# Layer-norm reciprocal square root rewritten, and the residual halves of the first feed-forward weight group deferred and moved from GpSimd to VectorE

A Trainium2 kernel in Tile, reviewed for correctness before it was run.

## The reference

~~~python
import math
import jax, jax.numpy as jnp
from jax import lax
import numpy as np
D_MODEL = 2048
BATCH = 1
SEQ = 256
DEPTH = 1
HEAD_DIM = 128
N_HEADS_A = 8
D_A = N_HEADS_A * HEAD_DIM
DILATION_PATTERNS = ((128, 1), (512, 4), (2048, 16))
N_BUCKETS = 32
MAX_DISTANCE = 2048
CHUNK = 128
N_GROUPS_B = 8
D_GROUP_B = 128
D_B = N_GROUPS_B * D_GROUP_B
D_FF = 4 * D_MODEL
D_IN = 3 * D_A + 2 * D_B + 2 * D_MODEL
SPLITS = tuple(np.cumsum([D_A, D_A, D_A, D_B, D_B, D_MODEL]).tolist())
ALPHA = (2 * DEPTH) ** 0.25
BETA = (8 * DEPTH) ** -0.25
LN_EPS = 1e-5
NEG_INF = -1e30
kernel_name = "hybrid_dilated_attn_gmlp_block"
def layer_norm(x, gain, bias):
    xf = x.astype(jnp.float32)
    mean = jnp.mean(xf, axis=-1, keepdims=True)
    var = jnp.mean(jnp.square(xf - mean), axis=-1, keepdims=True)
    y = (xf - mean) * lax.rsqrt(var + LN_EPS) * gain.astype(jnp.float32) + bias.astype(jnp.float32)
    return y.astype(x.dtype)
def t5_causal_bucket(n):
    max_exact = N_BUCKETS // 2
    nf = jnp.maximum(n, 1).astype(jnp.float32)
    large = max_exact + (jnp.log(nf / max_exact) / math.log(MAX_DISTANCE / max_exact)
                         * (N_BUCKETS - max_exact)).astype(jnp.int32)
    large = jnp.minimum(large, N_BUCKETS - 1)
    return jnp.where(n < max_exact, n, large)
def dilated_window_attention(q, k, v, rel_bias, window, dilation):
    B, S, H, Dh = q.shape
    nb = window // dilation
    L = S // dilation
    nblk = -(-L // nb)
    Lp = nblk * nb
    def to_sub(t):
        t = t.reshape(B, L, dilation, H, Dh).transpose(0, 2, 1, 3, 4)
        t = jnp.pad(t, ((0, 0), (0, 0), (0, Lp - L), (0, 0), (0, 0)))
        return t.reshape(B, dilation, nblk, nb, H, Dh)
    def with_prev(t):
        prev = jnp.concatenate([jnp.zeros_like(t[:, :, :1]), t[:, :, :-1]], axis=2)
        return jnp.concatenate([prev, t], axis=3)
    qs = to_sub(q)
    kw = with_prev(to_sub(k))
    vw = with_prev(to_sub(v))
    scores = jnp.einsum('brnqhd,brnkhd->brnhqk', qs, kw).astype(jnp.float32) * (HEAD_DIM ** -0.5)
    qi = jnp.arange(nb)[:, None]
    kj = jnp.arange(2 * nb)[None, :]
    steps = nb + qi - kj
    band = (steps >= 0) & (steps <= nb)
    blk = jnp.arange(nblk)[:, None, None]
    key_ok = (blk * nb + kj[None] - nb) >= 0
    mask = band[None] & key_ok
    bucket = t5_causal_bucket(jnp.clip(steps, 0, nb) * dilation)
    bias = jnp.transpose(rel_bias[bucket].astype(jnp.float32), (2, 0, 1))
    scores = jnp.where(mask[None, None, :, None], scores + bias[None, None, None], NEG_INF)
    m = jnp.max(scores, axis=-1, keepdims=True)
    p = jnp.exp(scores - m)
    den = jnp.sum(p, axis=-1, keepdims=True)
    out = jnp.einsum('brnhqk,brnkhd->brnqhd', p, vw.astype(jnp.float32))
    den_t = jnp.transpose(den[..., 0], (0, 1, 2, 4, 3))
    out = out / den_t[..., None]
    lse = jnp.transpose(m[..., 0], (0, 1, 2, 4, 3)) + jnp.log(den_t)
    def from_sub(t):
        rest = t.shape[5:]
        t = t.reshape((B, dilation, Lp, H) + rest)[:, :, :L]
        t = jnp.moveaxis(t, 1, 2)
        return t.reshape((B, S, H) + rest)
    return from_sub(out), from_sub(lse)
def token_mixers(x, w_in, rel_bias, ln_v_gain, ln_v_bias, w_spatial, b_spatial,
                 w_proj_a, w_proj_b, w_out):
    B, S, _ = x.shape
    proj = jnp.einsum('bsd,de->bse', x, w_in)
    q, k, v, u, vb, ga, gb = jnp.split(proj, SPLITS, axis=-1)
    q = q.reshape(B, S, N_HEADS_A, HEAD_DIM)
    k = k.reshape(B, S, N_HEADS_A, HEAD_DIM)
    v = v.reshape(B, S, N_HEADS_A, HEAD_DIM)
    outs, lses = [], []
    for window, dilation in DILATION_PATTERNS:
        o, l = dilated_window_attention(q, k, v, rel_bias, window, dilation)
        outs.append(o)
        lses.append(l)
    mix_w = jax.nn.softmax(jnp.stack(lses, axis=0), axis=0)
    attn = jnp.sum(mix_w[..., None] * jnp.stack(outs, axis=0), axis=0)
    attn = attn.astype(x.dtype).reshape(B, S, D_A)
    u = jax.nn.gelu(u)
    vb = layer_norm(jax.nn.gelu(vb), ln_v_gain, ln_v_bias)
    nc = S // CHUNK
    vr = vb.reshape(B, nc, CHUNK, N_GROUPS_B, D_GROUP_B)
    causal = jnp.tril(jnp.ones((CHUNK, CHUNK), dtype=bool))
    ws = jnp.where(causal[None], w_spatial, 0.0).astype(vr.dtype)
    z = jnp.einsum('gij,bcjgd->bcigd', ws, vr) + jnp.transpose(b_spatial)[None, None, :, :, None]
    gmlp = (u.reshape(B, nc, CHUNK, N_GROUPS_B, D_GROUP_B) * z).reshape(B, S, D_B)
    y_a = jnp.einsum('bse,ed->bsd', attn, w_proj_a)
    y_b = jnp.einsum('bse,ed->bsd', gmlp, w_proj_b)
    merged = jax.nn.sigmoid(ga) * y_a + jax.nn.sigmoid(gb) * y_b
    return jnp.einsum('bsd,de->bse', merged, w_out)
def squared_relu_mlp(h, w_ff1, b_ff1, w_ff2, b_ff2):
    a = jnp.square(jax.nn.relu(jnp.einsum('bsd,df->bsf', h, w_ff1) + b_ff1))
    return jnp.einsum('bsf,fd->bsd', a, w_ff2) + b_ff2
def setup_inputs(seed: int = 0) -> dict:
    key = jax.random.key(seed)
    ks = jax.random.split(key, 20)
    nrm = jax.random.normal
    f32 = jnp.float32
    x = nrm(ks[0], (BATCH, SEQ, D_MODEL), f32)
    col_scale = jnp.concatenate([
        jnp.ones((2 * D_A,), f32),
        BETA * jnp.ones((D_A,), f32),
        jnp.ones((2 * D_B + 2 * D_MODEL,), f32)]) * (D_MODEL ** -0.5)
    w_in = nrm(ks[1], (DEPTH, D_MODEL, D_IN), f32) * col_scale
    rel_bias = 0.1 * nrm(ks[2], (N_BUCKETS, N_HEADS_A), f32)
    ln_v_gain = 1.0 + 0.01 * nrm(ks[3], (DEPTH, D_B), f32)
    ln_v_bias = 0.01 * nrm(ks[4], (DEPTH, D_B), f32)
    w_spatial = nrm(ks[5], (DEPTH, N_GROUPS_B, CHUNK, CHUNK), f32) * (CHUNK ** -0.5)
    b_spatial = 1.0 + 0.01 * nrm(ks[6], (DEPTH, N_GROUPS_B, CHUNK), f32)
    w_proj_a = nrm(ks[7], (DEPTH, D_A, D_MODEL), f32) * (D_A ** -0.5) * BETA
    w_proj_b = nrm(ks[8], (DEPTH, D_B, D_MODEL), f32) * (D_B ** -0.5) * BETA
    w_out = nrm(ks[9], (DEPTH, D_MODEL, D_MODEL), f32) * (D_MODEL ** -0.5) * BETA
    ln1_gain = 1.0 + 0.01 * nrm(ks[10], (DEPTH, D_MODEL), f32)
    ln1_bias = 0.01 * nrm(ks[11], (DEPTH, D_MODEL), f32)
    w_ff1 = nrm(ks[12], (DEPTH, D_MODEL, D_FF), f32) * (D_MODEL ** -0.5) * BETA
    b_ff1 = 0.01 * nrm(ks[13], (DEPTH, D_FF), f32)
    w_ff2 = nrm(ks[14], (DEPTH, D_FF, D_MODEL), f32) * (D_FF ** -0.5) * BETA
    b_ff2 = 0.01 * nrm(ks[15], (DEPTH, D_MODEL), f32)
    ln2_gain = 1.0 + 0.01 * nrm(ks[16], (DEPTH, D_MODEL), f32)
    ln2_bias = 0.01 * nrm(ks[17], (DEPTH, D_MODEL), f32)
    return {"x": x, "w_in": w_in, "rel_bias": rel_bias, "ln_v_gain": ln_v_gain,
            "ln_v_bias": ln_v_bias, "w_spatial": w_spatial, "b_spatial": b_spatial,
            "w_proj_a": w_proj_a, "w_proj_b": w_proj_b, "w_out": w_out,
            "ln1_gain": ln1_gain, "ln1_bias": ln1_bias, "w_ff1": w_ff1, "b_ff1": b_ff1,
            "w_ff2": w_ff2, "b_ff2": b_ff2, "ln2_gain": ln2_gain, "ln2_bias": ln2_bias}
def reference(x, w_in, rel_bias, ln_v_gain, ln_v_bias, w_spatial, b_spatial,
              w_proj_a, w_proj_b, w_out, ln1_gain, ln1_bias, w_ff1, b_ff1,
              w_ff2, b_ff2, ln2_gain, ln2_bias):
    h = x
    for layer in range(DEPTH):
        mix = token_mixers(h, w_in[layer], rel_bias, ln_v_gain[layer], ln_v_bias[layer],
                           w_spatial[layer], b_spatial[layer], w_proj_a[layer],
                           w_proj_b[layer], w_out[layer])
        h = layer_norm(ALPHA * h + mix, ln1_gain[layer], ln1_bias[layer])
        ff = squared_relu_mlp(h, w_ff1[layer], b_ff1[layer], w_ff2[layer], b_ff2[layer])
        h = layer_norm(ALPHA * h + ff, ln2_gain[layer], ln2_bias[layer])
    return h
_first_inputs = setup_inputs
def setup_inputs(seed=0):
    import zlib
    import numpy as np
    out = dict(_first_inputs(seed))
    spreads = {}
    factors = {'rel_bias': 200.0,
     'ln_v_gain': 200.0,
     'ln_v_bias': 200.0,
     'b_spatial': 200.0,
     'ln1_gain': 148.31,
     'ln1_bias': 149.97,
     'b_ff1': 88.874,
     'b_ff2': 200.0,
     'ln2_gain': 195.594,
     'ln2_bias': 190.496,
     'w_proj_a': 6.112}
    for name, (base, spread) in spreads.items():
        noise = np.random.default_rng([zlib.crc32(name.encode()), seed]).standard_normal(out[name].shape)
        drawn = base * np.exp(spread * noise) if base else spread * noise
        out[name] = __import__('jax').numpy.asarray(drawn.astype(out[name].dtype))
    for name, factor in factors.items():
        out[name] = (out[name] * factor).astype(out[name].dtype)
    return out
_narrow_inputs = setup_inputs
def setup_inputs(seed=0):
    out = dict(_narrow_inputs(seed))
    wider = {'ln_v_gain': 10.56,
     'ln_v_bias': 10.43,
     'b_spatial': 6.78,
     'ln1_gain': 5.58,
     'ln1_bias': 5.58,
     'b_ff1': 5.54,
     'b_ff2': 12.0,
     'ln2_gain': 6.53,
     'ln2_bias': 6.53}
    for name, times in wider.items():
        mean = out[name].mean()
        out[name] = (mean + times * (out[name] - mean)).astype(out[name].dtype)
    return out
_drawn_inputs = setup_inputs
def setup_inputs(seed=0):
    import zlib
    import numpy as np
    out = dict(_drawn_inputs(seed))
    spreads = {}
    factors = {'b_ff2': 8.0}
    for name, (base, spread) in spreads.items():
        noise = np.random.default_rng([zlib.crc32(name.encode()), seed]).standard_normal(out[name].shape)
        drawn = base * np.exp(spread * noise) if base else spread * noise
        out[name] = __import__('jax').numpy.asarray(drawn.astype(out[name].dtype))
    for name, factor in factors.items():
        out[name] = (out[name] * factor).astype(out[name].dtype)
    return out
~~~

## The kernel before

This version passed the check below.

~~~python
import math
from contextlib import ExitStack
import numpy as np
import concourse.bass as bass
import concourse.tile as tile
from concourse import mybir
from concourse.masks import make_identity
from concourse._compat import with_exitstack
F32 = mybir.dt.float32
F32R = mybir.dt.float32r
I32 = mybir.dt.int32
AF = mybir.ActivationFunctionType
ALU = mybir.AluOpType
AX = mybir.AxisListType
P = 128
S = 256
NT = S // P
D = 2048
H = 8
DH = 128
DA = H * DH
G = 8
DB = G * 128
FF = 4 * D
CW = 512
KC = 4
KH = 2
NRAW = 3
RING = tuple(f"R{i}" for i in range(6))
LOOK = len(RING) - 1
NCT = CW // P
NBUCKET = 32
MAXDIST = 2048
ALPHA = 2.0 ** 0.25
EPS = 1e-5
NEG = -1e30
SCALE = DH ** -0.5
PATTERNS = ((128, 1), (512, 4), (2048, 16))
MAGIC = 0x5F3759DF
def shape_constants():
    m = np.arange(384)
    n = 255 - m
    nf = np.maximum(n, 1).astype(np.float32)
    ex = NBUCKET // 2
    large = ex + (np.log(nf / np.float32(ex)) / np.float32(math.log(MAXDIST / ex))
                  * np.float32(NBUCKET - ex)).astype(np.int32)
    bucket = np.where(n < ex, np.maximum(n, 0), np.minimum(large, NBUCKET - 1))
    def count(k):
        return sum(((k >= 0) & (k % d == 0) & (k <= w)).astype(np.float32) for w, d in PATTERNS)
    oh = np.zeros((P, 384), np.float32)
    oh[bucket, m] = 1.0
    oh[NBUCKET] = np.where(count(n) > 0, 0.0, NEG)
    mult = count(128 + np.arange(P)[:, None] - np.arange(256)[None, :])
    return oh, mult.astype(np.float32)
@with_exitstack
def block_kernel(ctx: ExitStack, tc: tile.TileContext, xT, x, w_in, rel_bias, lnv_g, lnv_b, wsT, b_sp,
                 w_pa, w_pb, w_out, ln1_g, ln1_b, ln1_gT, ln1_bT, w_ff1, b_ff1, w_ff2, b_ff2, ln2_g, ln2_b,
                 c_oh, c_mult, out):
    nc = tc.nc
    big = ctx.enter_context(tc.tile_pool(name="big", bufs=1))
    raws = ctx.enter_context(tc.tile_pool(name="raws", bufs=NRAW))
    work = ctx.enter_context(tc.tile_pool(name="work", bufs=2))
    small = ctx.enter_context(tc.tile_pool(name="small", bufs=2))
    dram = ctx.enter_context(tc.tile_pool(name="dram", bufs=1, space=bass.MemoryType.DRAM))
    ps = ctx.enter_context(tc.tile_pool(name="ps", bufs=6, space=bass.MemoryType.PSUM))
    psx = ctx.enter_context(tc.tile_pool(name="psx", bufs=2, space=bass.MemoryType.PSUM))
    ctx.enter_context(tc.manual_schedule())
    def f32(ap):
        return ap.bitcast(F32)
    def bcast(src, n, off=0):
        return bass.AP(tensor=src.tensor, offset=src.offset + off, ap=[[0, P], [1, n]])
    def hilo(hi, lo, src):
        nc.scalar.activation(hi, src, AF.Copy)
        nc.vector.tensor_tensor(lo, src, f32(hi), op=ALU.subtract)
    chunks, pieces, steps = [], [], []
    raw_t, load_with, split_with, load_post = {}, {}, {}, {}
    free = []
    state = dict(split=0)
    class Group:
        def __init__(self, src, col, nk, act, mode, evac, row=0, tags=(), sub=None, after=None):
            self.src, self.col, self.nk, self.act, self.mode, self.evac = src, col, nk, act, mode, evac
            self.row, self.tags, self.sub, self.after = row, tags, sub or nc.vector, after
            self.p = {}
    def add_pieces(g, sizes=None, cs=None):
        out = []
        for c in cs or range(g.nk // KC):
            r0 = g.row + c * KC * P
            chunks.append(g.src[r0:r0 + KC * P, g.col:g.col + CW].rearrange("(k p) n -> p k n", p=P))
            k0 = 0
            for n in (sizes or {}).get(c, (KH,) * (KC // KH)):
                out.append(len(pieces))
                pieces.append(dict(g=g, chunk=len(chunks) - 1, k0=k0, k=c * KC + k0, n=n, last=k0 + n == KC, uses=0))
                k0 += n
        return out
    def add_step(piece, part, first=False, last=False):
        pieces[piece]["uses"] += 1
        steps.append((piece, part, first, last))
        return len(steps) - 1
    def add_group(g, sizes=None):
        hs = add_pieces(g, sizes)
        for h in hs:
            add_step(h, "all", h == hs[0], h == hs[-1])
    def issue_load(j):
        if j >= len(chunks):
            return
        raw_t[j] = raws.tile([P, KC, CW], F32, name="raw")
        parts = [(h["k0"], h["n"]) for h in pieces if h["chunk"] == j] if j == 0 else [(0, KC)]
        for k0, n in parts:
            nc.sync.dma_start(raw_t[j][:, k0:k0 + n, :], chunks[j][:, k0:k0 + n, :])
            if j in load_with:
                load_with[j](k0, n)
    def emit_splits():
        while state["split"] < len(pieces):
            h = pieces[state["split"]]
            tags = h["g"].tags
            tag = next((t for t in free if t in tags), None) or next((t for t in free if t in RING), None)
            if tag is None:
                return
            free.remove(tag)
            if h["chunk"] in split_with:
                split_with[h["chunk"]](h["k0"], h["n"])
            n = h["n"]
            t = big.tile([P, 2, KH, CW], F32R, name="w2", tag=tag)
            h["tag"], h["hi"], h["lo"] = tag, t[:, 0, :n, :], t[:, 1, :n, :]
            sl = raw_t[h["chunk"]][:, h["k0"]:h["k0"] + n, :]
            if h["g"].sub is nc.gpsimd:
                nc.vector.tensor_copy(h["hi"], sl)
            else:
                nc.scalar.activation(h["hi"], sl, AF.Copy)
            h["g"].sub.tensor_tensor(h["lo"], sl, f32(h["hi"]), op=ALU.subtract)
            state["split"] += 1
            if h["last"]:
                issue_load(h["chunk"] + NRAW)
                for f in load_post.pop(h["chunk"], []):
                    f()
    def bank(g, i):
        if i not in g.p:
            g.p[i] = ps.tile([P, CW], F32, name="mm")
        return g.p[i]
    def run_step(s):
        piece, part, first, last = steps[s]
        h = pieces[piece]
        g, n, k0 = h["g"], h["n"], h["k"]
        hi, lo = h["hi"], h["lo"]
        if g.mode == "as":
            toks = range(NT) if part == "all" else [part]
            for i in toks:
                t, cs = (i[0], slice(i[1] * S, (i[1] + 1) * S)) if isinstance(i, tuple) else (i, slice(0, CW))
                p = bank(g, i)[:, cs]
                for kk in range(n):
                    av = g.act(k0 + kk)
                    ah, al = av[:, t * P:(t + 1) * P], av[:, S + t * P:S + (t + 1) * P]
                    nc.tensor.matmul(p, ah, hi[:, kk, cs], start=first and kk == 0, stop=False)
                    nc.tensor.matmul(p, ah, lo[:, kk, cs], start=False, stop=False)
                    nc.tensor.matmul(p, al, hi[:, kk, cs], start=False, stop=last and kk == n - 1)
        else:
            toks = {"lo01": (0, 1), "lo23": (2, 3)}.get(part, range(NCT))
            for ot in toks:
                p = bank(g, ot)
                ws_ = slice(ot * P, (ot + 1) * P)
                for kk in range(n):
                    av = g.act(k0 + kk)
                    st, en = first and kk == 0, last and kk == n - 1
                    if part == "all":
                        nc.tensor.matmul(p, hi[:, kk, ws_], av, start=st, stop=False)
                    if part in ("all", "lo01", "lo23"):
                        nc.tensor.matmul(p[:, :S], lo[:, kk, ws_], av[:, :S], start=False, stop=en)
                    if part in (0, 1):
                        ts = slice(part * P, (part + 1) * P)
                        nc.tensor.matmul(p.rearrange("p (a t) -> p a t", a=2)[:, :, ts], hi[:, kk, ws_],
                                         av.rearrange("p (a t) -> p a t", a=2)[:, :, ts], start=st, stop=False)
        h["uses"] -= 1
        if h["uses"] == 0:
            free.append(h["tag"])
        if last:
            for i in toks:
                g.evac(i, g.p.pop(i))
            if g.after and not g.p:
                g.after()
    later, rounds = [], []
    def halves(p, bias=None):
        t = work.tile([P, S], F32, name="half", tag="half", bufs=3)
        if bias is None:
            nc.scalar.activation(t, p[:, S:], AF.Copy)
        else:
            nc.scalar.activation(t, p[:, S:], AF.Identity, bias=bias)
        s = work.tile([P, S], F32, name="sum", tag="sum", bufs=7)
        nc.vector.tensor_tensor(s, p[:, :S], t, op=ALU.add)
        return s
    def quads(name, tags):
        return [big.tile([P, 4, 2 * S], F32R, name=f"{name}{i}", tag=t) for i, t in enumerate(tags)]
    xs = quads("xs", [f"S1{i}" for i in range(4)])
    qT = big.tile([P, H, S], F32, name="qT", tag="A0")
    kT = big.tile([P, H, S], F32, name="kT", tag="A1")
    vN = big.tile([P, NT, DA], F32, name="vN", tag="A2")
    Bt = big.tile([P, H, S], F32, name="Bt", tag="A3")
    attnT = quads("attnT", ["A4", "A5"])
    vb = big.tile([P, NT, DB], F32, name="vb", tag="S5")
    lnv = big.tile([P, 2, DB], F32, name="lnv", tag="S6")
    wb = big.tile([P, 2, G, P], F32, name="wb", tag="W")
    ws, bsp = wb[:, 0], wb[:, 1]
    mult = big.tile([P, S], F32, name="mult")
    ident = big.tile([P, P], F32, name="ident")
    bff1 = big.tile([P, FF // P], F32, name="bff1")
    gb1 = big.tile([P, 2, D // P], F32, name="gb1")
    tiles = {}
    def bias_rows():
        rb = work.tile([P, P], F32, name="rb", tag="pt")
        oh = work.tile([P, 384], F32, name="oh", tag="e")
        nc.gpsimd.memset(rb, 0.0)
        nc.gpsimd.memset(rb[NBUCKET:NBUCKET + 1, :H], 1.0)
        nc.sync.dma_start(rb[:NBUCKET, :H], rel_bias)
        nc.sync.dma_start(oh, c_oh)
        tiles["rb"], tiles["oh"] = rb, oh
    def bias_toeplitz():
        pr = psx.tile([P, CW], F32, name="aux")
        nc.tensor.matmul(pr[:, :384], tiles["rb"], tiles["oh"], start=True, stop=True)
        rows = work.tile([H, 384], F32, name="rows", tag="s")
        nc.scalar.activation(rows, pr[:H, :384], AF.Copy)
        scr = dram.tile([H, P, 384], F32, name="scr")
        nc.gpsimd.dma_start(scr, rows[:, None, :].to_broadcast([H, P, 384]))
        base = scr[:, :, :]
        nc.gpsimd.dma_start(Bt, bass.AP(tensor=base.tensor, offset=base.offset + P - 1,
                                        ap=[[383, P], [P * 384, H], [1, S]]))
    att = {}
    def attn_scores(h):
        p = psx.tile([P, CW], F32, name="aux")
        nc.tensor.matmul(p[:, :P], qT[:, h, :P], kT[:, h, :P], start=True, stop=True)
        nc.tensor.matmul(p[:, P:P + S], qT[:, h, P:], kT[:, h, :], start=True, stop=True)
        s = work.tile([P, P + S], F32, name="s", tag="s")
        ng = small.tile([P, NT], F32, name="ng")
        den = small.tile([P, NT], F32, name="den")
        for t, (sl, bt) in enumerate(((slice(0, P), Bt[:, h, P:]), (slice(P, P + S), Bt[:, h, :]))):
            nc.vector.scalar_tensor_tensor(s[:, sl], p[:, sl], SCALE, bt, op0=ALU.mult, op1=ALU.add)
            nc.vector.tensor_reduce(ng[:, t:t + 1], s[:, sl], axis=AX.X, op=ALU.max, negate=True)
        e = work.tile([P, P + S], F32, name="e", tag="e")
        for t, (sl, mu) in enumerate(((slice(0, P), mult[:, P:]), (slice(P, P + S), mult))):
            nc.scalar.activation(e[:, sl], s[:, sl], AF.Exp, bias=ng[:, t:t + 1])
            nc.vector.scalar_tensor_tensor(s[:, sl], e[:, sl], 1.0, mu, op0=ALU.mult, op1=ALU.mult,
                                           accum_out=den[:, t:t + 1])
        rec = small.tile([P, NT], F32, name="rec")
        nc.vector.reciprocal(rec, den)
        for t, sl in enumerate((slice(0, P), slice(P, P + S))):
            nc.vector.tensor_scalar(e[:, sl], s[:, sl], rec[:, t:t + 1], None, op0=ALU.mult)
        att[h] = e
    def attn_transpose(h):
        e = att[h]
        p = psx.tile([P, CW], F32, name="aux")
        for c in range(3):
            nc.tensor.transpose(p[:, c * P:(c + 1) * P], e[:, c * P:(c + 1) * P], ident)
        pt = work.tile([P, P + S], F32, name="pt", tag="pt")
        nc.scalar.activation(pt, p[:, :P + S], AF.Copy)
        att[h] = pt
    def attn_values(h):
        pt = att.pop(h)
        p = psx.tile([P, CW], F32, name="aux")
        nc.tensor.matmul(p[:, :S], vN[:, 0, h * DH:(h + 1) * DH], pt[:, :S], start=True, stop=False)
        nc.tensor.matmul(p[:, P:S], vN[:, 1, h * DH:(h + 1) * DH], pt[:, S:], start=False, stop=True)
        d = attnT[h // 4][:, h % 4, :]
        hilo(d[:, :S], d[:, S:], p[:, :S])
    def rsqrt(var, n):
        v = small.tile([P, n], F32, name="rv")
        hv = small.tile([P, n], F32, name="rh")
        y = small.tile([P, n], F32, name="ry")
        t = small.tile([P, n], F32, name="rt")
        nc.vector.tensor_scalar(v, var, EPS, None, op0=ALU.add)
        nc.vector.tensor_scalar(y.bitcast(I32), v.bitcast(I32), 1, None, op0=ALU.arith_shift_right)
        nc.vector.tensor_scalar(hv, v, -0.5, None, op0=ALU.mult)
        nc.vector.tensor_scalar(y.bitcast(I32), y.bitcast(I32), -1.0, float(MAGIC), op0=ALU.mult, op1=ALU.add)
        for _ in range(3):
            if n == 1:
                nc.vector.scalar_tensor_tensor(t, y, hv, y, op0=ALU.mult, op1=ALU.mult)
            else:
                nc.vector.tensor_tensor(t, y, y, op=ALU.mult)
                nc.vector.tensor_tensor(t, t, hv, op=ALU.mult)
            nc.vector.scalar_tensor_tensor(y, t, 1.5, y, op0=ALU.add, op1=ALU.mult)
        return y
    def ln_stats(t):
        mv = small.tile([P, 2], F32, name="mv", bufs=4)
        nc.vector.bn_aggr(mv, tiles["st"][:, t, :, :].rearrange("p a b -> p (a b)"))
        tiles["mv", t], tiles["r", t] = mv, rsqrt(mv[:, 1:2], 1)
    def ln_v_stats():
        st = tiles["vst"]
        mv = small.tile([P, NT, 2], F32, name="mvv")
        for t in range(NT):
            nc.vector.bn_aggr(mv[:, t, :], st[:, t, :, :].rearrange("p a b -> p (a b)"))
        tiles["vmv"], tiles["vr"] = mv, rsqrt(mv[:, :, 1], NT)
    def ln_v(t, c):
        mv, r = tiles["vmv"], tiles["vr"]
        sl = slice(c * CW, (c + 1) * CW)
        nc.vector.scalar_tensor_tensor(vb[:, t, sl], vb[:, t, sl], mv[:, t, 0:1], lnv[:, 0, sl],
                                       op0=ALU.subtract, op1=ALU.mult)
        nc.vector.scalar_tensor_tensor(vb[:, t, sl], vb[:, t, sl], r[:, t:t + 1], lnv[:, 1, sl],
                                       op0=ALU.mult, op1=ALU.add)
    def gmlp(g):
        uT = tiles["uT"]
        if g == 0:
            tiles["gmlpT"] = quads("gmlpT", ["S40", "S41"])
        p = psx.tile([P, CW], F32, name="aux")
        for c in range(NT):
            nc.tensor.matmul(p[:, c * P:(c + 1) * P], vb[:, c, g * P:(g + 1) * P], ws[:, g, :],
                             start=True, stop=True)
        z = work.tile([P, NT, P], F32, name="z", tag="half", bufs=3)
        nc.vector.tensor_tensor(z, p[:, :S].rearrange("p (c i) -> p c i", c=NT),
                                bsp[:, g:g + 1, :].to_broadcast([P, NT, P]), op=ALU.add)
        zz = work.tile([P, S], F32, name="zz", tag="sum", bufs=7)
        nc.vector.tensor_tensor(zz, z.rearrange("p c i -> p (c i)"), uT[:, g, :], op=ALU.mult)
        d = tiles["gmlpT"][g // 4][:, g % 4, :]
        rounds.append((hilo, d[:, :S], d[:, S:], zz))
    def ev_qk(dst, base):
        def ev(ot, p):
            t = work.tile([P, S], F32, name="half", tag="half", bufs=3)
            nc.scalar.activation(t, p[:, S:], AF.Copy)
            nc.vector.tensor_tensor(dst[:, base + ot, :], p[:, :S], t, op=ALU.add)
        return ev
    def ev_v(base):
        def ev(ot, p):
            nc.scalar.activation(vN[:, ot, base:base + CW], p, AF.Copy)
        return ev
    def ev_vb(c):
        def ev(ot, p):
            if c == 0 and ot == 0:
                tiles["vst"] = small.tile([P, NT, 2, 6], F32, name="vst", bufs=1)
            d = vb[:, ot, c * CW:(c + 1) * CW]
            nc.scalar.activation(d, p, AF.Gelu_apprx_tanh)
            nc.vector.bn_stats(tiles["vst"][:, ot, c, :], d)
        return ev
    def ev_u(base):
        def fin(ot, s):
            if base + ot == 0:
                tiles["uT"] = big.tile([P, G, S], F32, name="uT", tag="S6")
            nc.scalar.activation(tiles["uT"][:, base + ot, :], s, AF.Gelu_apprx_tanh)
        def ev(ot, p):
            later.append((fin, ot, halves(p)))
        return ev
    def ev_gate(w, g):
        def fin(ot, s):
            if w == 0 and ot == 0:
                tiles["G", g] = big.tile([P, 2, NCT, S], F32, name="gate", tag=f"A{g}")
            nc.scalar.activation(tiles["G", g][:, w, ot, :], s, AF.Sigmoid)
        def ev(ot, p):
            later.append((fin, ot, halves(p)))
        return ev
    def ev_ya(g):
        def fin(ot, s):
            gt = tiles["G", g]
            nc.vector.tensor_tensor(gt[:, 0, ot, :], gt[:, 0, ot, :], s, op=ALU.mult)
        def ev(ot, p):
            later.append((fin, ot, halves(p)))
        return ev
    def ev_yb(g):
        def fin(ot, s):
            if g == 0 and ot == 0:
                tiles["merged"] = quads("merged", [f"S1{i}" for i in range(4)])
            gt, d = tiles["G", g], tiles["merged"][g][:, ot, :]
            nc.vector.tensor_tensor(s, s, gt[:, 1, ot, :], op=ALU.mult)
            nc.vector.tensor_tensor(s, s, gt[:, 0, ot, :], op=ALU.add)
            rounds.append((hilo, d[:, :S], d[:, S:], s))
        def ev(ot, p):
            later.append((fin, ot, halves(p)))
        return ev
    def start_residual():
        for t in range(NT):
            tiles["y", t] = big.tile([P, D], F32, name="y", tag=f"S4{t}")
            nc.gpsimd.dma_start(tiles["y", t], x[t * P:(t + 1) * P, :])
        tiles["st"] = small.tile([P, NT, 4, 6], F32, name="st")
    def ev_out(c):
        def ev(t, p):
            y = tiles["y", t][:, c * CW:(c + 1) * CW]
            nc.vector.scalar_tensor_tensor(y, y, ALPHA, p, op0=ALU.mult, op1=ALU.add)
            nc.vector.bn_stats(tiles["st"][:, t, c, :], y)
            if c == 3:
                ln_stats(t)
                normalise(t, 0)
        return ev
    def normalise(t, c):
        z = tiles["y", t][:, c * CW:(c + 1) * CW]
        if c == 0:
            nc.vector.tensor_scalar(z, z, tiles["mv", t][:, 0:1], tiles["r", t], op0=ALU.subtract, op1=ALU.mult)
            neg = tiles["neg", t] = small.tile([P, 1], F32, name="neg")
            nc.vector.scalar_tensor_tensor(neg, tiles["mv", t][:, 0:1], -1.0, tiles["r", t], op0=ALU.mult, op1=ALU.mult)
        else:
            nc.scalar.activation(z, z, AF.Identity, bias=tiles["neg", t], scale=tiles["r", t])
    def ln1_part(t, c):
        if t == 0 and c == 0:
            tiles["hT"] = quads("hT", ["S5", "A4", "A5", "W"])
        p = psx.tile([P, CW], F32, name="aux")
        for kk in range(4):
            k = c * 4 + kk
            nc.tensor.transpose(p[:, kk * P:(kk + 1) * P], tiles["y", t][:, k * P:(k + 1) * P], ident)
        if c < 3:
            normalise(t, c + 1)
        for e in range(2):
            hf = work.tile([P, 2, P], F32, name="hf", tag="se"[e])
            for kk in range(2):
                k = c * 4 + 2 * e + kk
                src, gn, bn = p[:, (2 * e + kk) * P:(2 * e + kk + 1) * P], gb1[:, 0, k:k + 1], gb1[:, 1, k:k + 1]
                if e:
                    nc.vector.tensor_scalar(hf[:, kk, :], src, gn, bn, op0=ALU.mult, op1=ALU.add)
                else:
                    nc.scalar.activation(hf[:, kk, :], src, AF.Identity, bias=bn, scale=gn)
            d = tiles["hT"][c][:, 2 * e:2 * e + 2, :]
            hi, lo = d[:, :, t * P:(t + 1) * P], d[:, :, S + t * P:S + (t + 1) * P]
            if e:
                nc.vector.tensor_copy(hi, hf)
            else:
                nc.scalar.activation(hi, hf, AF.Copy)
            nc.vector.tensor_tensor(lo, hf, f32(hi), op=ALU.subtract)
    def load_wide(key, src, tag):
        tiles[key] = big.tile([P, D], F32, name="wide", tag=tag)
        nc.gpsimd.dma_start(tiles[key], bcast(src, D))
    def residual2(c, part):
        sl = slice(c * CW, (c + 1) * CW)
        bb = tiles["b_ff2"][:, sl]
        if part == 0:
            nc.vector.scalar_tensor_tensor(bb, tiles["ln1_b"][:, sl], ALPHA, bb, op0=ALU.mult, op1=ALU.add)
        else:
            y = tiles["y", part - 1][:, sl]
            nc.vector.scalar_tensor_tensor(y, y, ALPHA, tiles["ln1_g"][:, sl], op0=ALU.mult, op1=ALU.mult)
            nc.vector.tensor_tensor(y, y, bb, op=ALU.add)
    def ev_ff1(f):
        def fin(ot, s):
            if ot == 0:
                tiles["a", f] = big.tile([P, NCT, 2 * S], F32R, name="a", tag=f"A{f % 4}")
            a = tiles["a", f]
            q = work.tile([P, S], F32, name="sq", tag="sum", bufs=7)
            nc.vector.scalar_tensor_tensor(q, s, 0.0, s, op0=ALU.max, op1=ALU.mult)
            rounds.append((hilo, a[:, ot, :S], a[:, ot, S:], q))
        def ev(ot, p):
            k = f * NCT + ot
            later.append((fin, ot, halves(p, bff1[:, k:k + 1])))
        return ev
    NB = FF // 1024
    def ev_ff2(blk, c):
        def ev(i, p):
            t, half = i if isinstance(i, tuple) else (i, None)
            y = tiles["y", t][:, c * CW:(c + 1) * CW]
            if blk == NB - 1 and c == 0:
                tiles["st2", t] = small.tile([P, 8, 6], F32, name="st2")
            if half is None:
                nc.vector.tensor_tensor(y, y, p, op=ALU.add)
            else:
                ys = y[:, half * S:(half + 1) * S]
                nc.vector.tensor_tensor(ys, ys, p[:, half * S:(half + 1) * S], op=ALU.add)
            if blk == NB - 1:
                for e in range(2) if half is None else (half,):
                    nc.vector.bn_stats(tiles["st2", t][:, 2 * c + e, :], y[:, e * S:(e + 1) * S])
                if c == 3 and half in (None, 1):
                    ln2(t)
        return ev
    def ln2(t):
        gn, bn, y = tiles["ln2_g"], tiles["ln2_b"], tiles["y", t]
        cs = [slice(c * CW, (c + 1) * CW) for c in range(4)]
        mv = small.tile([P, 2], F32, name="mv", bufs=4)
        nc.vector.bn_aggr(mv, tiles["st2", t].rearrange("p a b -> p (a b)"))
        neg = small.tile([P, 1], F32, name="neg")
        nc.vector.tensor_scalar(neg, mv[:, 0:1], -1.0, None, op0=ALU.mult)
        for c in (3, 2):
            nc.scalar.activation(y[:, cs[c]], y[:, cs[c]], AF.Identity, bias=neg)
            nc.gpsimd.tensor_tensor(y[:, cs[c]], y[:, cs[c]], gn[:, cs[c]], op=ALU.mult)
        r = rsqrt(mv[:, 1:2], 1)
        nc.scalar.activation(y[:, cs[3]], y[:, cs[3]], AF.Copy, scale=r)
        nc.gpsimd.tensor_tensor(y[:, cs[3]], y[:, cs[3]], bn[:, cs[3]], op=ALU.add)
        rows = out[t * P:(t + 1) * P, :]
        nc.scalar.dma_start(rows[:, cs[3]], y[:, cs[3]])
        for c, parts in ((0, 1), (2, 1), (1, 2)):
            if c < 2:
                nc.vector.scalar_tensor_tensor(y[:, cs[c]], y[:, cs[c]], mv[:, 0:1], gn[:, cs[c]],
                                               op0=ALU.subtract, op1=ALU.mult)
            w = CW // parts
            for k in range(parts):
                sl = slice(c * CW + k * w, c * CW + (k + 1) * w)
                nc.vector.scalar_tensor_tensor(y[:, sl], y[:, sl], r, bn[:, sl], op0=ALU.mult, op1=ALU.add)
                nc.sync.dma_start(rows[:, sl], y[:, sl])
    def quad(key):
        return lambda k: tiles[key][k // 4][:, k % 4, :]
    tiles["xs"], tiles["attnT"] = xs, attnT
    actx = quad("xs")
    side = {}
    def at(s, f, *a):
        side.setdefault(s, []).append((f, a))
    o_q, o_k, o_v = 0, DA, 2 * DA
    o_u, o_vb, o_ga, o_gb = 3 * DA, 3 * DA + DB, 3 * DA + 2 * DB, 3 * DA + 2 * DB + D
    gs = [Group(w_in, o_v + i * CW, 16, actx, "as", ev_v(i * CW)) for i in range(2)]
    for c in range(4):
        for g in gs:
            hs = add_pieces(g, {0: (1,) * KC} if g is gs[0] else None, (c,))
            for h in hs:
                add_step(h, "all", c == 0 and h == hs[0], c == 3 and h == hs[-1])
    for i in range(2):
        add_group(Group(w_in, o_q + i * CW, 16, actx, "ws", ev_qk(qT, i * NCT)))
    for i in range(2):
        add_group(Group(w_in, o_k + i * CW, 16, actx, "ws", ev_qk(kT, i * NCT)))
    at(len(steps) - 10, bias_toeplitz)
    s_att = len(steps)
    for h in range(H):
        at(s_att + 1 + 2 * h, attn_scores, h)
        at(s_att + 4 + 2 * h, attn_transpose, h)
        at(s_att + 6 + 2 * h, attn_values, h)
    for i in range(2):
        add_group(Group(w_in, o_vb + i * CW, 16, actx, "as", ev_vb(i)))
    at(len(steps), ln_v_stats)
    for i in range(4):
        at(len(steps) + 1 + i, ln_v, i % 2, i // 2)
    for i in range(2):
        add_group(Group(w_in, o_u + i * CW, 16, actx, "ws", ev_u(i * NCT)))
    for g in range(G):
        at(len(steps) + 3 + 2 * g, gmlp, g)
    for i in range(4):
        add_group(Group(w_in, o_ga + i * CW, 16, actx, "ws", ev_gate(0, i)))
    for i in range(4):
        add_group(Group(w_in, o_gb + i * CW, 16, actx, "ws", ev_gate(1, i)))
    for i in range(4):
        add_group(Group(w_pa, i * CW, 8, quad("attnT"), "ws", ev_ya(i)))
        add_group(Group(w_pb, i * CW, 8, quad("gmlpT"), "ws", ev_yb(i), after=start_residual if i == 3 else None))
    for i in range(3):
        add_group(Group(w_out, i * CW, 16, quad("merged"), "as", ev_out(i)))
    spare = ("A0", "A1", "A2", "A3", "S6")
    wide = tuple(f"S1{i}" for i in range(4))
    at(len(steps), free.extend, spare)
    g = Group(w_out, 3 * CW, 16, quad("merged"), "as", ev_out(3), tags=spare)
    hs = add_pieces(g)
    for t in range(NT):
        for h in hs:
            s = add_step(h, t, h == hs[0], h == hs[-1])
        for c in range(4):
            at((s + 4 + c + (c == 3) if t == 0 else s + 5 + c), ln1_part, t, c)
    at(s + 9, free.extend, wide)
    g = Group(w_ff1, 0, 16, quad("hT"), "ws", ev_ff1(0), tags=spare, sub=nc.gpsimd)
    hs = add_pieces(g)
    for part in (0, 1, "lo01", "lo23"):
        for h in hs:
            s = add_step(h, part, part == 0 and h == hs[0], part not in (0, 1) and h == hs[-1])
    at(s + 1, load_wide, "ln2_b", ln2_b, "S6")
    def ff1(f):
        add_group(Group(w_ff1, f * CW, 16, quad("hT"), "ws", ev_ff1(f), tags=wide if f == 1 else ()))
    def ff2(blk, c):
        return Group(w_ff2, c * CW, 8, lambda k: tiles["a", 2 * blk + k // NCT][:, k % NCT, :], "as",
                     ev_ff2(blk, c), row=blk * 1024, tags=("A4", "A5", "W") if blk == NB - 1 else ())
    ff1(1)
    for key, src, tag in (("b_ff2", b_ff2, "S10"), ("ln1_b", ln1_b, "S11"), ("ln1_g", ln1_g, "S12"),
                          ("ln2_g", ln2_g, "S13")):
        at(len(steps) - 1, load_wide, key, src, tag)
    for i in range(4):
        for j in range(3):
            at(len(steps) + 4 + 3 * i + j, residual2, i, j)
    for b in range(1, NB):
        ff1(2 * b)
        ff1(2 * b + 1)
        if b == NB - 1:
            at(len(steps), free.extend, ("A4", "A5", "W"))
        for c in range(4):
            add_group(ff2(b - 1, c))
    for c in range(2):
        add_group(ff2(NB - 1, c))
    gs = [ff2(NB - 1, c) for c in range(2, 4)]
    hss = [add_pieces(g) for g in gs]
    for part, hs in ((0, hss[0]), (0, hss[1]), (1, hss[0]), ((1, 0), hss[1]), ((1, 1), hss[1])):
        for h in hs:
            add_step(h, part, h == hs[0], h == hs[-1])
    xr = xT.rearrange("(k p) s -> p k s", p=P)
    xraw = [big.tile([P, 8, S], F32, name="xraw", tag=f"S4{i}") for i in range(2)]
    def load_x(c):
        def f(k0, n):
            k = (c % 2) * 4 + k0
            nc.sync.dma_start(xraw[c // 2][:, k:k + n, :], xr[:, c * 4 + k0:c * 4 + k0 + n, :])
        return f
    def split_x(c):
        def f(k0, n):
            if c == 0:
                ks = [(k0, n)]
            else:
                ks = [(0, KC)] if k0 == 0 else []
            for k, m in ks:
                src = xraw[c // 2][:, (c % 2) * 4 + k:(c % 2) * 4 + k + m, :]
                hi, lo = xs[c][:, k:k + m, :S], xs[c][:, k:k + m, S:]
                nc.vector.tensor_copy(hi, src)
                nc.vector.tensor_tensor(lo, src, f32(hi), op=ALU.subtract)
        return f
    load_with.update({2 * c: load_x(c) for c in range(4)})
    split_with.update({2 * c: split_x(c) for c in range(4)})
    free.extend(RING)
    for j in range(NRAW):
        issue_load(j)
    make_identity(nc, ident)
    wide_loads = [(lnv[:, i, :], bcast(s, DB)) for i, s in enumerate((lnv_g, lnv_b))]
    wide_loads += [(ws, wsT), (bsp.rearrange("p g i -> p (g i)"), bcast(b_sp, DB)), (bff1, b_ff1),
                   (gb1[:, 0, :], ln1_gT), (gb1[:, 1, :], ln1_bT), (mult, c_mult)]
    for i, (d, s) in enumerate(wide_loads):
        load_post[7 + i] = [lambda d=d, s=s: nc.sync.dma_start(d, s)]
    load_post[6] = [bias_rows]
    def mask_spatial():
        nc.gpsimd.affine_select(ws, ws, pattern=[[0, G], [1, P]], compare_op=ALU.is_ge, fill=0.0,
                                base=0, channel_multiplier=-1)
    at(s_att, mask_spatial)
    for s in range(len(steps)):
        for f, a in side.get(s, []):
            if f == free.extend:
                f(*a)
        emit_splits()
        for _ in range(len(rounds)):
            f, *a = rounds.pop(0)
            f(*a)
        for _ in range(1 + (len(later) > 4) if later else 0):
            f, *a = later.pop(0)
            f(*a)
        run_step(s)
        for f, a in side.get(s, []):
            if f != free.extend:
                f(*a)
_OUTS = [((S, D), 'float32')]
def kernel(**inputs):
    import concourse.bacc as _bacc
    from concourse.bass_utils import run_bass_kernel_spmd as _run
    a = {k: np.asarray(v) for k, v in inputs.items()}
    oh, mult = shape_constants()
    c = np.ascontiguousarray
    feeds = [
        ("xT", c(a["x"][0].T)), ("x", c(a["x"][0])), ("w_in", c(a["w_in"][0])), ("rel_bias", c(a["rel_bias"])),
        ("lnv_g", c(a["ln_v_gain"][0])), ("lnv_b", c(a["ln_v_bias"][0])),
        ("wsT", c(a["w_spatial"][0].transpose(2, 0, 1))), ("b_sp", c(a["b_spatial"][0].reshape(-1))),
        ("w_pa", c(a["w_proj_a"][0])), ("w_pb", c(a["w_proj_b"][0])), ("w_out", c(a["w_out"][0])),
        ("ln1_g", c(a["ln1_gain"][0])), ("ln1_b", c(a["ln1_bias"][0])),
        ("ln1_gT", c(a["ln1_gain"][0].reshape(D // P, P).T)), ("ln1_bT", c(a["ln1_bias"][0].reshape(D // P, P).T)),
        ("w_ff1", c(a["w_ff1"][0])), ("b_ff1", c(a["b_ff1"][0].reshape(FF // P, P).T)),
        ("w_ff2", c(a["w_ff2"][0])), ("b_ff2", c(a["b_ff2"][0])),
        ("ln2_g", c(a["ln2_gain"][0])), ("ln2_b", c(a["ln2_bias"][0])),
        ("c_oh", oh), ("c_mult", mult),
    ]
    nc = _bacc.Bacc("TRN2", target_bir_lowering=False, num_devices=1, dynamic_dma_scratch_size=8192)
    arrays, args = {}, []
    for name, v in feeds:
        arrays[f"in_{name}_dram"] = v
        args.append(nc.dram_tensor(f"in_{name}_dram", v.shape, mybir.dt.from_np(v.dtype), kind="ExternalInput").ap())
    args.append(nc.dram_tensor("out_0_dram", (S, D), F32, kind="ExternalOutput").ap())
    with tile.TileContext(nc) as tc:
        block_kernel(tc, *args)
    r = _run(nc, [arrays], core_ids=[0])
    return r.results[0]["out_0_dram"].reshape(1, S, D)
~~~

## The change

The change shortens two serial stretches around the first layer norm. `rsqrt` drops the integer seed and takes its first estimate from a power on VectorE, followed by two Newton steps instead of three. For the first `w_ff1` group, ScalarE now makes the high halves, and all but the first `EARLY` low halves wait in a list `lows` until VectorE has time for them, since the low-half matmuls come last. The `ln1_part` calls are re-spaced to fit the new load on the engines.

~~~diff
--- before.py
+++ after.py
@@ -7,9 +7,8 @@
 from concourse.masks import make_identity
 from concourse._compat import with_exitstack
 F32 = mybir.dt.float32
 F32R = mybir.dt.float32r
-I32 = mybir.dt.int32
 AF = mybir.ActivationFunctionType
 ALU = mybir.AluOpType
 AX = mybir.AxisListType
 P = 128
@@ -28,16 +27,16 @@
 NRAW = 3
 RING = tuple(f"R{i}" for i in range(6))
 LOOK = len(RING) - 1
 NCT = CW // P
+EARLY = 3
 NBUCKET = 32
 MAXDIST = 2048
 ALPHA = 2.0 ** 0.25
 EPS = 1e-5
 NEG = -1e30
 SCALE = DH ** -0.5
 PATTERNS = ((128, 1), (512, 4), (2048, 16))
-MAGIC = 0x5F3759DF
 def shape_constants():
     m = np.arange(384)
     n = 255 - m
     nf = np.maximum(n, 1).astype(np.float32)
@@ -76,11 +75,11 @@
     raw_t, load_with, split_with, load_post = {}, {}, {}, {}
     free = []
     state = dict(split=0)
     class Group:
-        def __init__(self, src, col, nk, act, mode, evac, row=0, tags=(), sub=None, after=None):
+        def __init__(self, src, col, nk, act, mode, evac, row=0, tags=(), early=None, after=None):
             self.src, self.col, self.nk, self.act, self.mode, self.evac = src, col, nk, act, mode, evac
-            self.row, self.tags, self.sub, self.after = row, tags, sub or nc.vector, after
+            self.row, self.tags, self.early, self.after = row, tags, early, after
             self.p = {}
     def add_pieces(g, sizes=None, cs=None):
         out = []
         for c in cs or range(g.nk // KC):
@@ -108,11 +107,25 @@
         for k0, n in parts:
             nc.sync.dma_start(raw_t[j][:, k0:k0 + n, :], chunks[j][:, k0:k0 + n, :])
             if j in load_with:
                 load_with[j](k0, n)
+    lows = []
+    def emit_low(h):
+        sl = raw_t[h["chunk"]][:, h["k0"]:h["k0"] + h["n"], :]
+        nc.vector.tensor_tensor(h["lo"], sl, f32(h["hi"]), op=ALU.subtract)
+        if h["last"]:
+            issue_load(h["chunk"] + NRAW)
+            for f in load_post.pop(h["chunk"], []):
+                f()
+    def emit_lows(n):
+        for _ in range(n):
+            emit_low(lows.pop(0))
     def emit_splits():
         while state["split"] < len(pieces):
             h = pieces[state["split"]]
+            early = h["g"].early
+            if lows and early is None:
+                return
             tags = h["g"].tags
             tag = next((t for t in free if t in tags), None) or next((t for t in free if t in RING), None)
             if tag is None:
                 return
@@ -122,18 +135,14 @@
             n = h["n"]
             t = big.tile([P, 2, KH, CW], F32R, name="w2", tag=tag)
             h["tag"], h["hi"], h["lo"] = tag, t[:, 0, :n, :], t[:, 1, :n, :]
             sl = raw_t[h["chunk"]][:, h["k0"]:h["k0"] + n, :]
-            if h["g"].sub is nc.gpsimd:
-                nc.vector.tensor_copy(h["hi"], sl)
+            nc.scalar.activation(h["hi"], sl, AF.Copy)
+            state["split"] += 1
+            if early is not None and h["k"] >= early * KH:
+                lows.append(h)
             else:
-                nc.scalar.activation(h["hi"], sl, AF.Copy)
-            h["g"].sub.tensor_tensor(h["lo"], sl, f32(h["hi"]), op=ALU.subtract)
-            state["split"] += 1
-            if h["last"]:
-                issue_load(h["chunk"] + NRAW)
-                for f in load_post.pop(h["chunk"], []):
-                    f()
+                emit_low(h)
     def bank(g, i):
         if i not in g.p:
             g.p[i] = ps.tile([P, CW], F32, name="mm")
         return g.p[i]
@@ -258,17 +267,14 @@
         nc.tensor.matmul(p[:, P:S], vN[:, 1, h * DH:(h + 1) * DH], pt[:, S:], start=False, stop=True)
         d = attnT[h // 4][:, h % 4, :]
         hilo(d[:, :S], d[:, S:], p[:, :S])
     def rsqrt(var, n):
-        v = small.tile([P, n], F32, name="rv")
         hv = small.tile([P, n], F32, name="rh")
         y = small.tile([P, n], F32, name="ry")
         t = small.tile([P, n], F32, name="rt")
-        nc.vector.tensor_scalar(v, var, EPS, None, op0=ALU.add)
-        nc.vector.tensor_scalar(y.bitcast(I32), v.bitcast(I32), 1, None, op0=ALU.arith_shift_right)
-        nc.vector.tensor_scalar(hv, v, -0.5, None, op0=ALU.mult)
-        nc.vector.tensor_scalar(y.bitcast(I32), y.bitcast(I32), -1.0, float(MAGIC), op0=ALU.mult, op1=ALU.add)
-        for _ in range(3):
+        nc.vector.tensor_scalar(y, var, EPS, -0.5, op0=ALU.add, op1=ALU.mult)
+        nc.vector.tensor_scalar(hv, var, EPS, -0.5, op0=ALU.add, op1=ALU.mult)
+        for _ in range(2):
             if n == 1:
                 nc.vector.scalar_tensor_tensor(t, y, hv, y, op0=ALU.mult, op1=ALU.mult)
             else:
                 nc.vector.tensor_tensor(t, y, y, op=ALU.mult)
@@ -523,11 +529,14 @@
     for t in range(NT):
         for h in hs:
             s = add_step(h, t, h == hs[0], h == hs[-1])
         for c in range(4):
-            at((s + 4 + c + (c == 3) if t == 0 else s + 5 + c), ln1_part, t, c)
+            at(s + 4 + c if t == 0 else s + 5 + 2 * c, ln1_part, t, c)
     at(s + 9, free.extend, wide)
-    g = Group(w_ff1, 0, 16, quad("hT"), "ws", ev_ff1(0), tags=spare, sub=nc.gpsimd)
+    at(s + 3, emit_lows, 1)
+    for i in range(8 - EARLY - 1):
+        at(s + 12 + i, emit_lows, 1)
+    g = Group(w_ff1, 0, 16, quad("hT"), "ws", ev_ff1(0), tags=spare, early=EARLY)
     hs = add_pieces(g)
     for part in (0, 1, "lo01", "lo23"):
         for h in hs:
             s = add_step(h, part, part == 0 and h == hs[0], part not in (0, 1) and h == hs[-1])
~~~

## The check

The check is the build for the chip, then a run in the instruction-level simulator with its race detector on. The run must end, and the outputs must be finite and agree with the reference within bounds. The ways it can end:

A. it passes
B. a data race: two accesses to the same memory (SBUF, PSUM or DRAM) that nothing orders, a PSUM bank conflict among them
C. a semaphore race: a wait that different increments can meet, or an increment or clear that is not ordered with a wait and can change what the wait sees
D. deadlock or hang: instructions wait on each other for ever, whether the build finds the cycle, the simulator stops, or the run times out
E. NaN or inf turns up in an output or on the way
F. wrong values: finite, but they differ from the reference by more than the check allows
G. a read of memory that was never written or still holds another tile's data, or an access out of bounds
H. the build refuses the kernel: no space, an operand or instruction that the hardware rules do not allow, or a check of the builder such as low-precision accumulation
I. the chip stops the program with an error

## The review, before the run

Let L be the first step of the last `w_out` group. Its t=0 pass is L..L+7 and its t=1 pass L+8..L+15, so `s` is L+15 afterwards. The first `w_ff1` group runs part 0 at L+16..23, part 1 at L+24..31, `lo01` at L+32..39 and `lo23` at L+40..47.

**Deferred low halves (highest risk).** The group has 8 pieces, k = 0, 2, ..., 14. `h["k"] >= early * KH` is k >= 6, so 5 pieces enter `lows`. The pops are one at `s + 3` and `8 - EARLY - 1` = 4 at `s + 12 + i`: five in all, at L+18 and L+27..30. The first reader of any `lo` is at L+32, so every low half is written first. Parts 0 and 1 read only `hi`.

**Can a pop meet an empty list?** At L the ring holds `w_out` pieces 0..4, with one ring tag free plus five spare tags. `w_out` pieces 5..7 take A0, A1, A2. `w_ff1` pieces 0..2 take A3, S6 and the ring tag, which matches EARLY = 3. The t=1 steps free one tag each from L+8, so pieces 3..7 get high halves at L+9..13. All five are listed before L+18, and every `hi` exists before its part 0 step.

**Raw buffers, three slots.** `issue_load(h["chunk"] + NRAW)` moved into `emit_low`, so a slot is reloaded only after both reads of the chunk's last piece are emitted. Piece 1's low is immediate and loads the group's chunk 3 at L, before pieces 6 and 7 need it. Pieces 3, 5 and 7 release the next three loads at L+18, L+28 and L+30. The list is first-in, first-out, so loads stay in order. No slot waits for an instruction later in program order.

**Next group.** `if lows and early is None: return` holds back the f=1 pieces until L+31. The four `wide` tags were freed at L+24 and hold pieces 0..3. Ring tags return from L+42, so piece 4 is split at L+43 against its use at L+52. The f=1 steps start at L+48, so no missing `hi` arises.

**Tag reuse.** A weight tag returns to `free` only when `h["uses"]` is 0, after `lo23` for this group. A deferred low therefore cannot land in a reassigned slot. `load_wide` into S6 is at L+48.

**hT order.** `ln1_part(0, c)` now runs at L+11..14, before L+16. `ln1_part(1, c)` runs at L+20, 22, 24 and 26. Part 1 first reads quad c at L+24, 26, 28 and 30. Each write precedes its read in program order, and `normalise(t, c + 1)` still chains ahead of the next transpose.

**PSUM.** Bank counts and start flags are unchanged. Only the first part 0 matmul of each bank starts, and part 1 overwrites columns whose written-bits are clear, as the Trainium skill's "PSUM — Partial Sum Buffer" describes.

**rsqrt.** The seed is `nc.vector.tensor_scalar(y, var, EPS, -0.5, op0=ALU.add, op1=ALU.pow)`, which is (var+EPS)^-0.5. `hv` uses `op1=ALU.mult` and is -(var+EPS)/2. At the root t = -0.5, so `(t + 1.5) * y` returns y and the Newton steps only polish. The second layer norm's variance is about 3e7: y is 1.8e-4 and hv -1.6e7, with no overflow. Shapes [P,1] and strided [P,2] are those `v` took before. `I32` and `MAGIC` have no other reader, and no caller still passes `sub`.

**Engines.** Other weight groups already use the ScalarE rounding copy into F32R followed by the VectorE subtract. Low writes and the PE's high reads touch disjoint halves of the tile.

The place that deserves least trust is the power seed: it needs the builder to accept `pow` as a second op, and a poor seed would leave only two Newton steps to recover.

A 0.84, B 0.02, C 0.01, D 0.03, E 0.02, F 0.03, G 0.02, H 0.03, I 0.00

Forecast: A.

## The result

The version produced NaN or inf.

~~~text
NonfiniteError: hf_5090 has 1 nonfinite elements, 0.0030517578125%
~~~

## The repair

A later version passed the same check. Against the failing version:

~~~diff
--- before.py
+++ after.py
@@ -8,6 +8,7 @@
 from concourse._compat import with_exitstack
 F32 = mybir.dt.float32
 F32R = mybir.dt.float32r
+I32 = mybir.dt.int32
 AF = mybir.ActivationFunctionType
 ALU = mybir.AluOpType
 AX = mybir.AxisListType
@@ -36,6 +37,7 @@
 NEG = -1e30
 SCALE = DH ** -0.5
 PATTERNS = ((128, 1), (512, 4), (2048, 16))
+MAGIC = 0x5F3759DF
 def shape_constants():
     m = np.arange(384)
     n = 255 - m
@@ -268,12 +270,14 @@
         d = attnT[h // 4][:, h % 4, :]
         hilo(d[:, :S], d[:, S:], p[:, :S])
     def rsqrt(var, n):
+        v = small.tile([P, n], F32, name="rv")
         hv = small.tile([P, n], F32, name="rh")
         y = small.tile([P, n], F32, name="ry")
         t = small.tile([P, n], F32, name="rt")
-        nc.vector.tensor_scalar(y, var, EPS, -0.5, op0=ALU.add, op1=ALU.mult)
+        nc.vector.tensor_scalar(v, var, EPS, None, op0=ALU.add)
         nc.vector.tensor_scalar(hv, var, EPS, -0.5, op0=ALU.add, op1=ALU.mult)
-        for _ in range(2):
+        nc.vector.tensor_scalar(y.bitcast(I32), v.bitcast(I32), -0.5, float(MAGIC), op0=ALU.mult, op1=ALU.add)
+        for _ in range(3):
             if n == 1:
                 nc.vector.scalar_tensor_tensor(t, y, hv, y, op0=ALU.mult, op1=ALU.mult)
             else:
~~~

## Which parts matter

Each of these was run through the same check:

- only the part of the repair at lines 11 to 11 (from `AF = mybir.ActivationFunctionType`) of the failing version: produced NaN or inf, as before
- only the part of the repair at lines 39 to 39 (from `def shape_constants():`) of the failing version: produced NaN or inf, as before
- only the part of the repair at lines 271 to 271 (from `hv = small.tile([P, n], F32, name="rh")`) of the failing version: produced NaN or inf, as before
- the repair without its part at lines 274 to 276 (from `nc.vector.tensor_scalar(y, var, EPS, -0.5, op0=ALU.add, op1=ALU.mult)`) of the failing version: produced NaN or inf, as before

## Why

**The fault.** The changed seed line in `rsqrt` is

`nc.vector.tensor_scalar(y, var, EPS, -0.5, op0=ALU.add, op1=ALU.mult)`

It computes y = -(var+EPS)/2, which is not an estimate of (var+EPS)^-0.5. The next line, for `hv`, is the same except for its destination. So the iteration starts at y = hv = -v/2, with v = var+EPS: negative, and growing in size with v where the root shrinks.

**The arithmetic.** Each pass computes t = hv·y², then y = (t + 1.5)·y.

- Pass 1: t = -v³/8, so y = (1.5 - v³/8)(-v/2). For large v this is about v⁴/16.
- Pass 2: t is about -v⁹/512, so y is about -v¹³/8192.

In `ln_v_stats` the variance is small, roughly 0.35 for gelu of unit-variance data. There y ends near -0.39 where about 1.7 is right: finite, wrong in size and in sign.

In `ln_stats` the variance is large. `b_spatial` has a mean of about 200, and a rough estimate through `w_pb`, the gate and `w_out` puts v near 640, with some rows higher. At v = 640, r is about -4e32. At v = 900, r is about -3e34.

`normalise` multiplies by r. An entry three deviations out (90) at v = 900 gives about 2.8e36, still finite. `ln1_part` then applies `gn`, about 148, while writing `hf`. The result is about 4e38, above the fp32 limit of 3.4e38.

This fits the message. `hf` is `[P, 2, P]`, or 32768 elements, and 1/32768 is 0.0030517578125%. With about the thirteenth power of v in r, only the most extreme entry of a high-variance row need cross the limit. `y`, `neg` and the transposed values stay finite, so `hf` is named first.

**The repair.** `v` is written as var+EPS. The seed becomes `nc.vector.tensor_scalar(y.bitcast(I32), v.bitcast(I32), -0.5, float(MAGIC), op0=ALU.mult, op1=ALU.add)`, the bit-pattern estimate with the shift folded into the multiply. That seed is positive and within a few percent of the root, so the passes converge. This cures the arithmetic and does not merely silence the check.

**What the runs decide.** `I32`, `MAGIC` or the `v` tile alone each fail as before, and the repair without lines 274 to 276 fails as before. Those lines carry the cure. The three definitions only supply names that the new seed line uses.

Lines 274 to 276 also hold the change from `range(2)` to `range(3)`, and no run separates it from the seed. By the arithmetic, a third pass from the bad seed diverges further at the large v of `ln_stats`, and two passes from the bit seed would already reach an error of a few parts per million (not run). So the count is not what removed the overflow.

The deferred low halves, `EARLY`, `emit_lows` and the re-spaced `ln1_part` calls are untouched by the repair and stand in the passing version. They have no part in the fault.

**Not settled.** The actual row variances, which row and `hf` tile were hit, and whether the element was inf or NaN are not shown. The variances here are estimates from the input scales.

## On a chip

It would do harm on a chip: the Trainium skill's "VectorE: DVE Perf Modes" gives fp32 internal compute, so the same wrong seed would yield wrong layer norms at the variances estimated here, and overflow wherever the variance is large enough. This rests on that page and the code's arithmetic; no chip run is shown.

## The review in hindsight

The review went wrong in its rsqrt paragraph: "The seed is `nc.vector.tensor_scalar(y, var, EPS, -0.5, op0=ALU.add, op1=ALU.pow)`, which is (var+EPS)^-0.5." The diff prints `op1=ALU.mult` on that line. The quotation names the value that the seed ought to estimate, (var+EPS)^-0.5, but its instruction is not what is printed. The paragraph under The change also speaks of "a power on VectorE", which the printed line does not contain.

The convergence argument after it leaned on that: "At the root t = -0.5", and "no overflow" for a variance of 3e7.

Setting the `y` and `hv` lines side by side would have shown one expression written to two tiles. Putting numbers through the two passes would then have given a negative result at v = 0.35 and about -v¹³/8192 at v in the hundreds, which points to E or F.

The review did name the seed as the place of least trust, but for builder acceptance and for a "poor seed", not for the operator actually written. Its account of the deferred low halves, the five pops and the raw slots agrees with the later pass, which keeps those lines unchanged.

## What to carry to other kernels

When a change replaces the seed of a Newton iteration, copy the operator names character by character and put real numbers through every pass, at the smallest and the largest value that each caller feeds it. Two adjacent lines that compute the same expression into different tiles are a reason to check whether one operator is wrong. A bad seed can stay finite through the routine and overflow several instructions later, so the tile that the tool names may be only the place where a large gain tipped it over.
